# A change to a kernel

A Trainium2 kernel in raw Bass. Each change is traced through the code before it is run; then its result is given, and at the end why.

## The inputs

From the reference program:

~~~python
D_MODEL = 1024
BATCH = 1
SEQ = 256
DEPTH = 2
N_ATTN = (DEPTH + 1) // 2
N_LRU = DEPTH // 2
N_DENSE = (DEPTH + 1) // 2
N_MOE = DEPTH // 2
N_HEADS = 8
HEAD_DIM = D_MODEL // N_HEADS // 2
V_DIM = 2 * HEAD_DIM
Q_BLOCK = 128
SCALE = HEAD_DIM ** -0.5
NEG_INF = -1e30
NUM_BUCKETS = 32
MAX_EXACT = NUM_BUCKETS // 2
MAX_DISTANCE = 128
D_RNN = 1280
N_LRU_BLOCKS = 10
LRU_BLOCK = D_RNN // N_LRU_BLOCKS
CONV_WIDTH = 4
LRU_C = 8.0
D_FF = 2816
N_EXPERTS = 8
TOP_K = 2
D_FF_EXPERT = 3584
NORM_EPS = 1e-6
SUBLN_EPS = 1e-5
kernel_name = "hybrid_diffattn_rglru_moe"
~~~

The reference program's inputs, by name, type and shape:

~~~text
x: float32 [1, 256, 1024]
norm_mix: float32 [2, 1024]
norm_ffn: float32 [2, 1024]
norm_final: float32 [1024]
rel_bias: float32 [32, 8]
attn_w_qkv: float32 [1, 1024, 3072]
attn_w_o: float32 [1, 1024, 1024]
attn_lambda_q1: float32 [1, 64]
attn_lambda_k1: float32 [1, 64]
attn_lambda_q2: float32 [1, 64]
attn_lambda_k2: float32 [1, 64]
attn_subln: float32 [1, 128]
lru_w_in: float32 [1, 1024, 2560]
lru_conv_w: float32 [1, 4, 1280]
lru_conv_b: float32 [1, 1280]
lru_gate_a_w: float32 [1, 10, 128, 128]
lru_gate_a_b: float32 [1, 1280]
lru_gate_x_w: float32 [1, 10, 128, 128]
lru_gate_x_b: float32 [1, 1280]
lru_lambda: float32 [1, 1280]
lru_w_out: float32 [1, 1280, 1024]
ffn_w_gate: float32 [1, 1024, 2816]
ffn_w_up: float32 [1, 1024, 2816]
ffn_w_down: float32 [1, 2816, 1024]
moe_router: float32 [1, 1024, 8]
moe_w_gate: float32 [1, 8, 1024, 3584]
moe_w_up: float32 [1, 8, 1024, 3584]
moe_w_down: float32 [1, 8, 3584, 1024]
~~~

## The kernel

This version passes the check below. Parts that the changes do not touch are left out, as marked.

~~~python
import math
from contextlib import ExitStack
import numpy as np
import concourse.bass as bass
from concourse import mybir
F32 = mybir.dt.float32
F32R = mybir.dt.float32r
BF16 = mybir.dt.bfloat16
I32 = mybir.dt.int32
ALU = mybir.AluOpType
ACT = mybir.ActivationFunctionType
AX_X = mybir.AxisListType.X
P = 128
# ... lines 14 to 19 left out
def build_trunk(nc, x, norm_mix, norm_ffn, norm_final, rel_bias, w_qkv, w_o, lq1, lk1, lq2, lk2, subln,
                w_in, conv_w, conv_b, ga_w, ga_b, gx_w, gx_b, lam_p, w_out,
                f_gate, f_up, f_down, router, m_gate, m_up, m_down, out):
    _, S, D = x.shape
    NB = S // P
    KC = D // P
    HEADS = rel_bias.shape[1]
# ... lines 27 to 30 left out
    LAM_INIT = 0.8 - 0.6 * math.exp(0.0)
# ... lines 32 to 34 left out
    E = m_gate.shape[1]
# ... lines 36 to 46 left out
    PIECE = 2048
# ... lines 48 to 53 left out
    static = []
    wq = w_qkv[0]
    for pair in range(HEADS // 2):
        static += [cols8(wq, 256 * pair), cols8(wq, D + 256 * pair)]
    P_V = len(static)
    for part in range(2):
# ... lines 60 to 93 left out
    XR, WR, HR = 3, 4, 4
# ... lines 95 to 97 left out
    def land_slot(n):
        return XR + n % WR if n < P_MOE else (n - P_MOE) % (XR + WR)
# ... lines 100 to 104 left out
    def half_slot(n):
        return n % HR if n < P_MOE else HALF[(n - P_MOE) % PASS]
# ... lines 107 to 128 left out
    with ExitStack() as ctx:
        def sb(name, shape, dt=F32):
            return ctx.enter_context(nc.sbuf_tensor(name, shape, dt))
        def sem(name):
            return ctx.enter_context(nc.semaphore(name))
        w_ring = sb("w_ring", [P, WR, PIECE])
        w_hi = sb("w_hi", [P, HR, PIECE], F32R)
        w_lo = sb("w_lo", [P, HR, PIECE], F32R)
        xres = sb("xres", [P, NB, D])
        hn = sb("hn", [P, NB, D])
# ... lines 139 to 143 left out
        ident = sb("ident", [P, P])
# ... lines 145 to 150 left out
        ss = small[:, 2:4]
        rstd = small[:, 4:6]
        nt = small[:, 6:8]
        lam_e = small[:, 10:12]
        ntmp = small[:, 12:14]
        sd = small[:, 8:10]
# ... lines 157 to 164 left out
        warm = small[:, 370:375]
# ... lines 166 to 181 left out
        gcol = small[:, 392:392 + 4 * KC]
        ss4 = small[:, 426:430].rearrange("p (b h) -> p b h", b=NB)
        sub_col = small[:, 392 + 4 * KC:393 + 4 * KC]
# ... lines 185 to 192 left out
        qT = work[:, 0:2048].rearrange("p (h t) -> p h t", h=HEADS)
        kT = work[:, 2048:4096].rearrange("p (h t) -> p h t", h=HEADS)
# ... lines 195 to 202 left out
        g_rows = work[0:4 * KC + 1, 10624:10752]
# ... lines 204 to 219 left out
        root_row = hn[:, 1, 0:S]
# ... lines 221 to 234 left out
        pair = work[:, 2240:2368].rearrange("p (b e f) -> p b e f", b=NB, e=E)
# ... lines 236 to 241 left out
        def land(n):
            s = land_slot(n)
            return x_ring[:, s, :] if s < XR else w_ring[:, s - XR, :]
# ... lines 245 to 247 left out
        ps = ctx.enter_context(nc.psum_tensor("ps", [P, 8, 512], F32))
# ... lines 249 to 257 left out
        landed = [sem(f"landed{s}") for s in range(XR + WR)]
        hi_ready, lo_ready, piece_used = sem("hi_ready"), sem("lo_ready"), sem("piece_used")
        in_x, in_table = [sem(f"in_x{b}") for b in range(NB)], sem("in_table")
        in_small, in_gain, in_lru, in_rel, rel_out = (sem("in_small"), sem("in_gain"),
                                                            sem("in_lru"), sem("in_rel"), sem("rel_out"))
        consts, late_consts = sem("consts"), sem("late_consts")
        dve_link, act_link, pool_link = sem("dve_link"), sem("act_link"), sem("pool_link")
        x_ready, sq_ready, var_ready, root_ready, hn_ready = (sem("x_ready"), sem("sq_ready"), sem("var_ready"),
                                                              sem("root_ready"), sem("hn_ready"))
        xt_ps, xt_hi_ok, xt_lo_ok = sem("xt_ps"), sem("xt_hi_ok"), sem("xt_lo_ok")
        prm_ps, prm_ok, rel_row_ok = sem("prm_ps"), sem("prm_ok"), sem("rel_row_ok")
        in_rows, sub_ok, osq_ok = sem("in_rows"), sem("sub_ok"), sem("osq_ok")
        lam_dot, lam_exp, decay_exp, decay_in = sem("lam_dot"), sem("lam_exp"), sem("decay_exp"), sem("decay_in")
        q_out, k_out, v_out_a, v_out_d = sem("q_out"), sem("k_out"), sem("v_out_a"), sem("v_out_d")
# ... lines 272 to 287 left out
        ys_hi, ys_lo, sc_ps, sc_ok, out_done = sem("ys_hi"), sem("ys_lo"), sem("sc_ps"), sem("sc_ok"), sem("out_done")
        member_ok, slot_ps, slot_ok, ys_ok = sem("member_ok"), sem("slot_ps"), sem("slot_ok"), sem("ys_ok")
        slot_link, col_ok, y_done = sem("slot_link"), sem("col_ok"), sem("y_done")
        last_ok = sem("last_ok")
# ... lines 292 to 318 stand in the diff
                if n == P_IN - 3:
                    sp.wait_ge(on_ready, 4)
                    sp.dma_start(gain[:, :], norm_ffn[1:2, :].to_broadcast([P, D])).then_inc(in_gain, 16)
                    sp.dma_start(wga, ga_w[0].rearrange("n d e -> d n e")).then_inc(in_lru, 16)
                    sp.dma_start(wgx, gx_w[0].rearrange("n d e -> d n e")).then_inc(in_lru, 16)
                load(n, static[n])
            sp.wait_ge(y_ok, 4)
# ... lines 326 to 332 stand in the diff
            with nc.sync.If(total > E):
                with nc.sync.Fori(E, total) as p:
                    e = nc.sync.value_load(small[0:1, bass.ds(p + (312 - E), 1)].bitcast(I32), min_val=0,
                                           max_val=E - 1)
                    for j, src in enumerate(expert_pieces(e)):
                        load(P_MOE + j, src, uses=p)
            sp.wait_ge(rows_in_x, total * 16 + (INIT - 16))
# ... lines 340 to 346 stand in the diff
        def _(pool):
            nc.gpsimd.memset(ident[:, :], 0.0).then_inc(pool_link, 1)
            nc.gpsimd.memset(tri[:, :], 0.0).then_inc(pool_link, 1)
            pool.wait_ge(pool_link, 2)
            nc.gpsimd.affine_select(out=ident[:, :], in_=ident[:, :], compare_op=ALU.not_equal, fill=1.0,
                                    base=0, pattern=[[-1, P]], channel_multiplier=1).then_inc(consts, 1)
            with nc.allow_non_contiguous_dma(reason="small parameters"):
# ... lines 354 to 356 left out
                for k, (src, n) in enumerate(rows):
# ... lines 358 to 361 left out
                nc.gpsimd.tensor_scalar(relT, relT, 1.0 / SCALE, None, ALU.mult).then_inc(rel_scaled, 1)
                pool.wait_ge(rel_scaled, 1)
                buckets = [bucket_of(n, BUCKETS, BUCKETS // 2, 128) for n in range(S)]
                single = BUCKETS // 2
                nc.gpsimd.tensor_copy(rel_row[:, P - 1:P - 1 + single], relT[:, 0:single])
                for k in range(single, BUCKETS):
                    n0, n1 = P - 1 + buckets.index(k), P - 1 + S - buckets[::-1].index(k)
                    ins = nc.gpsimd.tensor_copy(rel_row[:, n0:n1], relT[:, k:k + 1].to_broadcast([HEADS, n1 - n0]))
# ... lines 370 to 372 left out
                for k, a in enumerate((lq1, lk1, lq2, lk2)):
                    pool.dma_start(lamv[:, k, :], a[0:1, :].to_broadcast([P, HD])).then_inc(in_small, 16)
                pool.dma_start(rw[:, :, :], router[0].rearrange("(c p) e -> p c e", p=P)).then_inc(in_small, 16)
            pool.wait_ge(rel_out, 16)
            skew = bass.AP(rel_scratch.tensor, 0, [[1, P], [3 * P, HEADS], [1, S]])
# ... lines 378 to 388 left out
            nc.gpsimd.iota(spare_row, pattern=[[1, 1]], base=1 + S, channel_multiplier=1,
# ... lines 390 to 397 left out
            pool.wait_ge(in_gain, 16)
            for k, (b, o) in enumerate(H_PARTS):
                pool.wait_ge(x_ready, 10 + k)
# ... lines 401 to 407 stand in the diff
                pool.wait_ge(slot_ok, p + 2)
                nc.gpsimd.sem_inc(pool_go, 1)
                nc.gpsimd.indirect_dma_start(out=fetched, out_offset=None, in_=h_rows[:, :],
                                             in_offset=bass.IndirectOffsetOnAxis(ap=fetch_rows, axis=0),
                                             ).then_inc(rows_in_h, 16)
            def add_back(p):
# ... lines 414 to 417 left out
                nc.gpsimd.indirect_dma_start(out=x_rows[:, :],
                                             out_offset=bass.IndirectOffsetOnAxis(ap=add_rows, axis=0),
                                             in_=y_rows, in_offset=None, compute_op=ALU.add).then_inc(rows_in_x, 16)
# ... lines 421 to 430 left out
            for half in range(2):
                o = slice(512 * half, 512 * half + 512)
                pool.wait_ge(sc_ok, 1 + 2 * half)
                nc.gpsimd.tensor_tensor(hn[:, 0, o], xres[:, 0, o], gain[:, o], ALU.mult).then_inc(xg_ok, 1)
        @block.scalar
        def _(act):
            links = [0]
            done = [0]
            def copy(out, in_):
                return nc.scalar.activation(out, in_, ACT.Copy)
            def hi_upto(n):
                while done[0] <= n:
                    k = done[0]
                    act.wait_ge(landed[land_slot(k)], 16 * landings(k))
                    if k >= half_back(k):
                        act.wait_ge(piece_used, k - half_back(k) + 1)
# ... lines 447 to 457 stand in the diff
                if t:
                    act.wait_ge(x_ready, 4 * (t - 1) + (2 + 2 * b if t == 3 else 3 + b))
                else:
                    act.wait_ge(in_x[b], 16)
                if (t, b) == (3, 1):
                    act.wait_ge(sq_ready, 2 * t + 1)
                nc.scalar.activation(row_squares if t == 3 else hn[:, b, :], xres[:, b, :], ACT.Square,
                                     accum_out=ss[:, b:b + 1]).then_inc(sq_ready, 1)
            def xt_gain(g, chunks, banks, count):
                for c in chunks:
                    act.wait_ge(xt_ps, count + c + 1)
                    o = 256 * (c // len(banks))
                    nc.scalar.activation(xt_hi[:, c, :], ps[:, banks[c % len(banks)], o:o + 256], ACT.Copy,
                                         scale=gcol[:, g + c:g + c + 1]).then_inc(xt_hi_ok, 1)
            def root(t):
                act.wait_ge(var_ready, t + 1)
                nc.scalar.activation(sd, nt, ACT.Sqrt).then_inc(root_ready, 1)
            def xt_sub(count, banks, c0):
                for j, b in enumerate(banks):
                    act.wait_ge(xt_ps, count + j + 1)
                    nc.scalar.activation(xt_hi[:, c0 + 2 * j:c0 + 2 * j + 2, :].rearrange("p c t -> p (c t)"), ps[:, b, :],
                                         ACT.Copy, scale=sub_col).then_inc(xt_hi_ok, 1)
            def exps(h):
                act.wait_ge(masked, 4 * (h + 1))
                for c in range(2):
                    for b in range(2):
                        seg = ex[:, h % 2, c, 256 * (1 - b):256 + 128 * (1 - b)]
                        k = 2 * c + b
                        nc.scalar.activation(seg, seg, ACT.Exp, bias=mx[:, h % 2, k:k + 1], scale=-1.0,
                                             accum_out=es[:, h % 2, k:k + 1]).then_inc(exp_done, 1)
            def aT_out(h):
                act.wait_ge(t_done, h + 1)
                copy(aT[h], ps[:, 2, 0:384]).then_inc(aT_ok, 1)
            def o_square(j):
# ... lines 492 to 504 stand in the diff
                                     ACT.Sqrt).then_inc(oroot, 1)
            def second_hi(m):
                if m == 0:
# ... lines 508 to 542 stand in the diff
            aT_out(1)
            hi_upto(9)
# ... lines 545 to 551 stand in the diff
            aT_out(3)
            hi_upto(11)
            exps(5)
            aT_out(4)
            hi_upto(12)
            exps(6)
            v_evac(P_V + 1, 0, 6)
            aT_out(5)
            exps(7)
            o_square(0)
            o_square(1)
# ... lines 563 to 568 stand in the diff
            hi_upto(14)
            o_square(2)
            o_square(3)
            head_root(1)
# ... lines 573 to 579 stand in the diff
            hi_upto(P_FFN + 2)
            root(1)
            def aT_split_hi(k, subs):
                act.wait_ge(ft, k + 1)
                b = k % 2
                copy(aT_hi[:, 0:subs, P * b:P * b + P],
                     ps[:, 2 + b, 0:P * subs].rearrange("p (s t) -> p s t", s=subs)).then_inc(fh, 1)
            for i in range(FC + 1):
# ... lines 588 to 593 left out
                act.wait_ge(piece_used, f_gate_at(i) + (1 if last else 2))
                if i == 0:
                    act.wait_ge(rstd_ok, 2)
                for b in range(NB):
                    cols = 256 if last else CW
                    nc.scalar.activation(act_f[:, b, 0:cols], ps[:, b, 0:cols], ACT.Silu,
                                         scale=rstd[:, b:b + 1]).then_inc(fs, 1)
# ... lines 601 to 611 left out
            def recurrence_gates(j):
# ... lines 613 to 625 left out
                for m in range(2):
                    b = 2 * j + m
                    nc.scalar.activation(rt[:, b, :], ra[:, b, :], ACT.Tanh,
                                         scale=decay[:, b:b + 1]).then_inc(t_ok, 1)
# ... lines 630 to 636 left out
            for g in range(2):
                n0, n1 = g * RB // 2, (g + 1) * RB // 2
                nc.scalar.activation(hs[:, n0:n1, :], rt[:, n0:n1, :], ACT.Sqrt, scale=-1.0).then_inc(sqt_ok, 1)
            hi_upto(P_IN + RB - 1)
            for b in range(RB):
                nc.scalar.activation(ra[:, b, :], ra[:, b, :], ACT.Exp, scale=decay2[:, b:b + 1]).then_inc(a_ok, 1)
            act.wait_ge(sqt_ok, 2)
            def gelu(j):
                pair = gate[:, 2 * j:2 * j + 2, :]
                act.wait_ge(gate_raw, j + 1)
                nc.scalar.activation(pair, pair, ACT.Gelu_apprx_tanh).then_inc(gelu_ok, 1)
            def y_high(j):
                act.wait_ge(y_ok, j + 1)
                copy(yT_hi[:, 2 * j:2 * j + 2, :], gate[:, 2 * j:2 * j + 2, :]).then_inc(yh_ok, 1)
# ... lines 651 to 667 left out
            copy(xtf[:, 0:4, 0:P], ps[:, 0, :].rearrange("p (c t) -> p c t", c=4)).then_inc(xtf_a, 1)
            square_sum(3, 0)
            act.wait_ge(xt_ps, 30)
            copy(xtf[:, 0:4, P:S], ps[:, 6, :].rearrange("p (c t) -> p c t", c=4)).then_inc(xtf_a, 1)
# ... lines 672 to 687 left out
            def expert(p, final=False):
# ... lines 689 to 713 left out
                if not isinstance(p, int):
# ... lines 715 to 717 left out
                    nc.scalar.activation(y_rows, ps[:, D0:D0 + 2, :].rearrange("p a n -> p (a n)"), ACT.Copy,
                                         scale=slot_cur[:, 1:2]).then_inc(ys_ok, 1)
# ... lines 720 to 755 left out
            def y_high_rows(half):
                act.wait_ge(y_done, half + 1)
                nc.scalar.activation(y_hi[:, 512 * half:512 * half + 512], ps[:, D0 + half, :], ACT.Copy,
                                     scale=slot_cur[:, 1:2]).then_inc(ys_hi, 1)
            def out_squares(half, b):
                o = slice(512 * half, 512 * half + 512)
                act.wait_ge(sc_ok, NB * half + b + 1)
                nc.scalar.activation(squares[:, b, o], xres[:, b, o], ACT.Square, scale=D ** -0.5,
                                     accum_out=ss4[:, b, half:half + 1]).then_inc(sq_ready, 1)
# ... lines 765 to 771 left out
            act.wait_ge(rstd_ok, 5)
            for half in range(2):
                o = slice(512 * half, 512 * half + 512)
                act.wait_ge(xg_ok, 4 + half)
                nc.scalar.activation(hn[:, 0, o], hn[:, 0, o], ACT.Copy, scale=rstd[:, 0:1]).then_inc(out_ok, 1)
            for half in range(2):
                o = slice(512 * half, 512 * half + 512)
                act.wait_ge(out_ok, half + 1)
                act.dma_start(out[0, 0:P, o], hn[:, 0, o]).then_inc(out_done, 16)
        @block.vector
        def _(dve):
# ... lines 783 to 785 left out
            def link(ins):
                links[0] += 1
                ins.then_inc(dve_link, 1)
                dve.wait_ge(dve_link, links[0])
            def lo_upto(n):
                while done[0] <= n:
                    k = done[0]
                    dve.wait_ge(hi_ready, k + 1)
                    V.tensor_tensor(w_lo[:, half_slot(k), :], land(k), w_hi[:, half_slot(k), :].bitcast(F32),
                                    ALU.subtract).then_inc(lo_ready, 1)
                    done[0] += 1
            def rsqrt(out, var, root_of, tmp, last=None):
                link(V.reciprocal(out, root_of))
                link(V.scalar_tensor_tensor(tmp, out, -0.5, out, ALU.mult, ALU.mult))
                link(V.tensor_tensor(tmp, tmp, var, ALU.mult))
                if last is None:
                    link(V.scalar_tensor_tensor(out, tmp, 1.5, out, ALU.add, ALU.mult))
                else:
                    V.scalar_tensor_tensor(out, tmp, 1.5, out, ALU.add, ALU.mult).then_inc(rstd_ok, 1)
                    dve.wait_ge(rstd_ok, last)
            def variance(t):
                dve.wait_ge(sq_ready, 2 * t + 2)
                V.tensor_scalar(nt, ss, 1.0 / D, 1e-6, ALU.mult, ALU.add).then_inc(var_ready, 1)
            def inverse_root(t):
                dve.wait_ge(var_ready, t + 1)
                dve.wait_ge(root_ready, t + 1)
                rsqrt(rstd, nt, sd, ntmp, t + 1)
            def norm(t, gains):
# ... lines 814 to 816 left out
                for b in range(NB):
                    V.scalar_tensor_tensor(hn[:, b, :], xres[:, b, :], rstd[:, b:b + 1], gain[:, :],
                                           ALU.mult, ALU.mult).then_inc(hn_ready, 1)
            def xt_gain(g, chunks, banks, count):
                for c in chunks:
                    dve.wait_ge(xt_hi_ok, count + c + 1)
                    o = 256 * (c // len(banks))
                    V.scalar_tensor_tensor(xt_lo[:, c, :], ps[:, banks[c % len(banks)], o:o + 256],
                                           gcol[:, g + c:g + c + 1], xt_hi[:, c, :].bitcast(F32),
                                           ALU.mult, ALU.subtract).then_inc(xt_lo_ok, 1)
            def xt_sub(count, banks, c0):
                for j, b in enumerate(banks):
                    dve.wait_ge(xt_hi_ok, count + j + 1)
                    chunks = slice(c0 + 2 * j, c0 + 2 * j + 2)
                    V.scalar_tensor_tensor(xt_lo[:, chunks, :].rearrange("p c t -> p (c t)"), ps[:, b, :], sub_col,
                                           xt_hi[:, chunks, :].rearrange("p c t -> p (c t)").bitcast(F32),
                                           ALU.mult, ALU.subtract).then_inc(xt_lo_ok, 1)
            def mask(h):
# ... lines 835 to 839 left out
                for c in range(2):
                    for b in range(2):
                        n0, n1 = 256 * (1 - b), 256 + 128 * (1 - b)
                        k = 2 * c + b
                        V.tensor_tensor_reduce(out=ex[:, h % 2, c, n0:n1], in0=ps[:, 4 + c, n0:n1],
                                               in1=bias[:, h, P * (b + 1) - 1::-1], scale=-SCALE, scalar=3e38, op0=ALU.add,
                                               op1=ALU.min, accum_out=mx[:, h % 2, k:k + 1]).then_inc(masked, 1)
            def mix(h):
                dve.wait_ge(exp_done, 4 * (h + 1))
                r, e, s, m = er[:, h], ex[:, h % 2], es[:, h % 2], ratio[:, h % 2]
                link(V.reciprocal(r, s))
                link(V.scalar_tensor_tensor(m, s[:, 0:2], neg_lam, r[:, 2:4], ALU.mult, ALU.mult))
# ... lines 852 to 863 stand in the diff
                    return oss[:, i, 8 * k:8 * k + 8]
                def by_head(a):
                    return a.rearrange("p (h b) -> p h b", b=NB)
                link(V.tensor_tensor(by_head(st(3)), inv, inv, ALU.mult))
                for j in range(2):
                    dve.wait_ge(osq_ok, 2 * k + j + 1)
                    link(V.tensor_reduce(st(2)[:, 4 * j:4 * j + 4], o_sq[:, 4 * j:4 * j + 4, :], axis=AX_X, op=ALU.add))
                link(V.scalar_tensor_tensor(st(0), st(2), 1.0 / VD, st(3), ALU.mult, ALU.mult))
                V.tensor_scalar(st(0), st(0), 1e-5, None, ALU.add).then_inc(ovar, 1)
                dve.wait_ge(oroot, k + 1)
                rsqrt(st(2), st(0), st(1), st(3))
                link(V.tensor_tensor(by_head(st(2)), by_head(st(2)), inv, ALU.mult))
                for j in range(2):
                    V.tensor_tensor(o_pair[:, 2 * k + j, :].rearrange("p (n e) -> p n e", n=4),
                                    ps[:, O_BANKS[2 * k + j], :].rearrange("p (n e) -> p n e", n=4),
                                    st(2)[:, 4 * j:4 * j + 4].unsqueeze(2).to_broadcast([P, 4, VD]),
                                    ALU.mult).then_inc(on_ready, 1)
            def add_to_x(bank, b, half):
                xs = xres[:, b, 512 * half:512 * half + 512]
                V.tensor_tensor(xs, xs, ps[:, bank, :], ALU.add).then_inc(x_ready, 1)
            def second_lo(m):
                dve.wait_ge(hi_ready if m else w1_hi, 1 + m)
                V.tensor_tensor(head_cols(w_lo[:, half_slot(1), :], m), head_cols(land(1), m),
# ... lines 887 to 918 stand in the diff
            for k in range(2):
                V.tensor_tensor_reduce(out=lamj, in0=lamv[:, 2 * k, :], in1=lamv[:, 2 * k + 1, :], scale=1.0, scalar=0.0,
                                       op0=ALU.mult, op1=ALU.add, accum_out=lam_e[:, k:k + 1]).then_inc(lam_dot, 1)
                dve.wait_ge(lam_dot, k + 1)
            k_evac(3, 1)
            mask(1)
            dve.wait_ge(lam_exp, 1)
# ... lines 926 to 931 stand in the diff
            dve.wait_ge(prm_ps, 1)
            V.tensor_copy(prm, ps[:, 7, 0:8 * RB]).then_inc(prm_ok, 1)
            dve.wait_ge(prm_ok, 1)
            link(V.tensor_scalar(lt[:, 0, :], lamp, -1.0, None, ALU.mult))
            V.tensor_tensor(lt[:, 0, :], lt[:, 0, :], lamp, ALU.max).then_inc(dl_ok, 1)
            k_evac(5, 2)
# ... lines 938 to 947 stand in the diff
            mask(5)
            mix(4)
            lo_upto(10)
# ... lines 951 to 953 left out
            v_evac(P_V + 1, 0, 7)
# ... lines 955 to 959 left out
            dve.wait_ge(sub_ok, 1)
            xt_sub(8, (4, 5), 0)
            v_evac(P_V + 3, 1, 1)
# ... lines 963 to 967 left out
            dve.wait_ge(piece_used, P_WO + 3)
# ... lines 969 to 973 left out
            dve.wait_ge(piece_used, P_FFN)
# ... lines 975 to 979 left out
            def aT_split_lo(k, subs):
                dve.wait_ge(fh, k + 1)
                b = k % 2
                V.tensor_tensor(aT_lo[:, 0:subs, P * b:P * b + P],
                                ps[:, 2 + b, 0:P * subs].rearrange("p (s t) -> p s t", s=subs),
                                aT_hi[:, 0:subs, P * b:P * b + P].bitcast(F32), ALU.subtract).then_inc(fl, 1)
# ... lines 986 to 999 left out
            for i in range(FC + 1):
# ... lines 1001 to 1009 left out
                dve.wait_ge(piece_used, up_end)
                for b in range(NB):
                    cols = 256 if last else CW
                    dve.wait_ge(fs, 2 * i + b + 1)
                    V.scalar_tensor_tensor(act_f[:, b, 0:cols], ps[:, 2 + b, 0:cols], rstd[:, b:b + 1],
# ... lines 1015 to 1023 left out
            xt_gain(G_MIX1, range(4), L_BANKS, 20)
            dve.wait_ge(piece_used, P_IN)
            add_to_x(7, 1, 1)
            xt_gain(G_MIX1, range(4, 8), L_BANKS, 20)
            variance(2)
            inverse_root(2)
            V.memset(xb[:, :, 0:3], 0.0).then_inc(xb_zero, 1)
# ... lines 1031 to 1040 stand in the diff
            for j in range(RB // 2):
                dve.wait_ge(piece_used, P_IN + j + 1)
                if j:
                    dve.wait_ge(xc_ok, j)
                    times_root(xb[:, :, 3:3 + S], bank_pair(j % 2)).then_inc(xb_ok, 1)
                else:
                    link(V.tensor_tensor(xb[:, 0, 3:3 + S], ps[:, 0, 0:S], root_row, ALU.mult))
                    V.tensor_tensor(xb[:, 1, 3:3 + S], ps[:, 7, 0:S], root_row, ALU.mult).then_inc(xb_ok, 1)
# ... lines 1049 to 1052 left out
                for m in range(2):
                    b = 2 * j + m
                    V.tensor_scalar(xc[:, j % 2, m, :], xb[:, m, 3:3 + S], cvw[:, 3, b:b + 1], cvb[:, b:b + 1],
                                    ALU.mult, ALU.add).then_inc(dve_link, 1)
                links[0] += 2
                dve.wait_ge(dve_link, links[0])
                for tap in range(3):
                    for m in range(2):
                        b = 2 * j + m
                        ins = V.scalar_tensor_tensor(xc[:, j % 2, m, :], xb[:, m, tap:tap + S], cvw[:, tap, b:b + 1],
                                                     xc[:, j % 2, m, :], ALU.mult, ALU.add)
# ... lines 1064 to 1076 left out
            def scans(n0, n1):
                for n in range(n0, n1):
                    V.tensor_tensor_scan(hs[:, n, :], ra[:, n, :], ix[:, n, :], 0.0, ALU.mult,
                                         ALU.add).then_inc(dve_link, 1)
                    links[0] += 1
                dve.wait_ge(dve_link, links[0])
            def y_product(j):
                pair = gate[:, 2 * j:2 * j + 2, :]
                dve.wait_ge(gelu_ok, j + 1)
                V.tensor_tensor(pair, pair, hs[:, 2 * j:2 * j + 2, :], ALU.mult).then_inc(y_ok, 1)
            def y_low(j):
                dve.wait_ge(yh_ok, j + 1)
                V.tensor_tensor(yT_lo[:, 2 * j:2 * j + 2, :], gate[:, 2 * j:2 * j + 2, :],
                                yT_hi[:, 2 * j:2 * j + 2, :].bitcast(F32), ALU.subtract).then_inc(yl_ok, 1)
# ... lines 1091 to 1214 left out
            def expert(p, final=False):
# ... lines 1216 to 1243 left out
                def slots_in(bank, count):
# ... lines 1245 to 1247 left out
                    V.scalar_tensor_tensor(slot_next[:, 0:1], ps[:, bank, 0:1], -1.0, spare, ALU.add,
                                           ALU.add).then_inc(slot_link, 1)
# ... lines 1250 to 1266 left out
                if not final:
                    V.tensor_copy(member[:, :, 1:2], combs[:, :, bass.ds(p + 1, 1)]).then_inc(member_ok, 1)
                    V.tensor_copy(g_cur.unsqueeze(2), slots[:, :, bass.ds(p + 1, 1)]).then_inc(col_ok, 1)
# ... lines 1270 to 1278 left out
                if final:
                    dve.wait_ge(oht_ps, 1)
                    V.tensor_copy(onehotT, ps[:, TB, 0:S]).then_inc(oht_ok, 1)
# ... lines 1282 to 1305 left out
                if not final:
                    for j, b in enumerate((GB + 1, UB + 1)):
                        dve.wait_ge(gat_hi, p * 2 + (2 + j + 1))
                        V.tensor_tensor(xt_lo[:, 4 * j:4 * j + 4, 0:P], ps[:, b, :].rearrange("p (c t) -> p c t", c=4),
                                        xt_hi[:, 4 * j:4 * j + 4, 0:P].bitcast(F32), ALU.subtract).then_inc(gat_lo, 1)
# ... lines 1311 to 1319 left out
            for half in range(2):
                o = slice(512 * half, 512 * half + 512)
                dve.wait_ge(ys_hi, half + 1)
                V.scalar_tensor_tensor(y_lo[:, o], ps[:, D0 + half, :], slot_cur[:, 1:2], y_hi[:, o].bitcast(F32),
                                       ALU.mult, ALU.subtract).then_inc(ys_lo, 1)
                if half == 0:
                    dve.wait_ge(x_back, 16)
                for b in range(NB):
                    dve.wait_ge(sc_ps, NB * half + b + 1)
                    V.tensor_tensor(xres[:, b, o], xres[:, b, o], ps[:, NB * half + b, :], ALU.add).then_inc(sc_ok, 1)
            dve.wait_ge(sq_ready, 2 * 4 + 4)
            V.scalar_tensor_tensor(nt.unsqueeze(2), ss4[:, :, 0:1], 1e-6, ss4[:, :, 1:2], ALU.add,
# ... lines 1332 to 1338 stand in the diff
                                       ALU.mult, ALU.mult).then_inc(hn_ready, 1)
        @block.tensor
        def _(pe):
            T = nc.tensor
            def mm3(acc, xh, xl, wh, wl, start, stop, weights_stay=False):
                terms = ((xh, wh), (xl, wh), (xh, wl))
                for k, (a, b) in enumerate(terms):
                    stationary, moving = (b, a) if weights_stay else (a, b)
                    ins = T.matmul(acc, stationary, moving, start=start and k == 0, stop=stop and k == 2)
                return ins
            def piece(n):
                pe.wait_ge(lo_ready, n + 1)
                return w_hi[:, half_slot(n), :], w_lo[:, half_slot(n), :]
            def project8(n, bank, xt_from=None, each=2):
                wh, wl = (w.rearrange("p (c n) -> p c n", c=KC) for w in piece(n))
                for m in range(2):
                    for c in range(KC):
                        if xt_from is not None and m == 0 and c % each == 0:
                            pe.wait_ge(xt_lo_ok, xt_from + c // each + 1)
                        ins = mm3(ps[:, bank, 256 * m:256 * m + 256], xt_hi[:, c, :], xt_lo[:, c, :],
                                  wh[:, c, P * m:P * m + P], wl[:, c, P * m:P * m + P], c == 0, c == KC - 1, True)
                ins.then_inc(piece_used, 1)
            def project4(n, banks, half, cs=range(4), xt_from=None):
# ... lines 1362 to 1369 left out
                if 3 in cs:
                    ins.then_inc(piece_used, 1)
            def down(n, banks, ah, al, subs, first, last, bank_free=None):
# ... lines 1373 to 1381 left out
                ins.then_inc(piece_used, 1)
            def down_bank(n, bank, k, ah, al, subs, last):
# ... lines 1384 to 1388 left out
                ins.then_inc(piece_used if last else sum_ps, 1)
# ... lines 1390 to 1407 left out
            def keep_warm(bank, n):
                for _ in range(n):
                    T.matmul(ps[:, bank, :], xt_hi[:, 0, 0:P], xt_hi[:, 0:2, :], start=True, stop=True)
            def scores(h):
                if h:
                    pe.wait_ge(masked, 4 * h)
                pe.wait_ge(q_out, h // 2 + 1)
                pe.wait_ge(k_out, h // 2 + 1)
                for c in range(2):
                    rows = slice(HD * c, HD * c + HD)
                    T.matmul(ps[:, 4 + c, 0:256], qT[rows, h, P:S], kT[rows, h, 0:S], start=True, stop=True)
                    ins = T.matmul(ps[:, 4 + c, 256:384], qT[rows, h, 0:P], kT[rows, h, 0:P], start=True, stop=True)
                ins.then_inc(s_done, 1)
            def turn(h):
# ... lines 1422 to 1424 left out
                for k in range(3):
                    ins = T.transpose(ps[:, 2, P * k:P * k + P], ex[:, h % 2, 0, P * k:P * k + P], ident[:, :])
                ins.then_inc(t_done, 1)
            def values(h):
                pe.wait_ge(aT_ok, h + 1)
                e, a = slice(VD * h, VD * h + VD), aT[h]
                bank, o = O_BANKS[h // 2], 256 * (h % 2)
                T.matmul(ps[:, bank, o:o + P], a[:, 256:384], v[:, 0, e], start=True, stop=True)
# ... lines 1433 to 1479 stand in the diff
            turn(0)
            scores(2)
            pe.wait_ge(k_out, 2)
            project8(5, 1)
            turn(1)
            scores(3)
            pe.wait_ge(q_out, 3)
            project8(6, 0)
            turn(2)
            scores(4)
            pe.wait_ge(k_out, 3)
            project8(7, 1)
# ... lines 1492 to 1500 left out
            pe.wait_ge(q_out, 4)
            pe.wait_ge(k_out, 4)
            project4(P_V + 2, (0, 1), 0, range(2))
            pe.wait_ge(v_out_a, 1)
            pe.wait_ge(v_out_d, 1)
# ... lines 1506 to 1515 left out
            pe.wait_ge(v_out_a, 2)
            pe.wait_ge(v_out_d, 2)
# ... lines 1518 to 1527 left out
            for b, bank in enumerate((6, 7)):
# ... lines 1529 to 1535 left out
                else:
                    ins.then_inc(piece_used, 1)
# ... lines 1538 to 1543 left out
            def narrow(n, banks, cs=range(KC)):
# ... lines 1545 to 1550 left out
                if KC - 1 in cs:
                    ins.then_inc(piece_used, 1)
# ... lines 1553 to 1856 left out
~~~

## The check

Each version is built for the chip and then run in the instruction-level simulator with its race detector on. The run must end, and the outputs must be finite and agree with the reference within bounds. A version can fail by a data race, a semaphore race, a deadlock, NaN or inf, wrong values, a read of memory that it has not written, or a refusal by the build. The simulator fills memory that was never written with NaN and refuses most reads of bytes that still belong to an earlier tile.

## Change 1, to the kernel above

~~~diff
--- before.py
+++ after.py
@@ -292,27 +292,28 @@
         rows_in_h, rows_in_x, x_back = sem("rows_in_h"), sem("rows_in_x"), sem("x_back")
         pool_go = sem("pool_go")
         xg_ok, out_ok = sem("xg_ok"), sem("out_ok")
-        hn_b1 = sem("hn_b1")
+        root0_ps, in_g1 = sem("root0_ps"), sem("in_g1")
         w1_hi, w1_lo = sem("w1_hi"), sem("w1_lo")
         sroot_ps, sroot_ok = sem("sroot_ps"), sem("sroot_ok")
         root_ps, gate_raw, ixs_ok = sem("root_ps"), sem("gate_raw"), sem("ixs_ok")
-        in_w0, w0_hi, w0_lo, rel_scaled = sem("in_w0"), sem("w0_hi"), sem("w0_lo"), sem("rel_scaled")
+        in_w0 = [sem(f"in_w0_{k}") for k in range(2)]
+        w0_hi, w0_lo, rel_scaled = sem("w0_hi"), sem("w0_lo"), sem("rel_scaled")
         in_g, g_ps, gcol_ok, rw_ok = sem("in_g"), sem("g_ps"), sem("gcol_ok"), sem("rw_ok")
         sum_ps, rstd_ok, hcol_lo = sem("sum_ps"), sem("rstd_ok"), sem("hcol_lo")
         INIT = 32
+        W0_PARTS = ((0, 2), (2, 4), (4, 8))
         block = ctx.enter_context(nc.Block())
         @block.sync
         def _(sp):
-            for b in range(NB):
-                sp.dma_start(xres[:, b, :], x[0, b * P:(b + 1) * P, :]).then_inc(in_x[b], 16)
+            sp.dma_start(xres[:, 0, :], x[0, 0:P, :]).then_inc(in_x[0], 16)
             def load(n, src, uses=0):
                 if n >= WR:
                     sp.wait_ge(lo_ready, uses * PASS + (n - land_back(n) + 1))
                 dst = land(n)[:, 0:src.shape[1] * src.shape[2]]
                 sp.dma_start(dst.rearrange("p (c n) -> p c n", c=src.shape[1]), src).then_inc(landed[land_slot(n)], 16)
-            for part in range(2):
-                sp.dma_start(land(0)[:, 1024 * part:1024 * part + 1024].rearrange("p (c n) -> p c n", c=4),
-                             static[0][:, 4 * part:4 * part + 4, :]).then_inc(landed[land_slot(0)] if part else in_w0, 16)
+            for part, (c0, c1) in enumerate(W0_PARTS):
+                sp.dma_start(land(0)[:, 256 * c0:256 * c1].rearrange("p (c n) -> p c n", c=c1 - c0),
+                             static[0][:, c0:c1, :]).then_inc(landed[land_slot(0)] if part == 2 else in_w0[part], 16)
             for n in range(1, WR):
                 load(n, static[n])
             for n in range(WR, P_MOE):
@@ -326,7 +327,7 @@
             with nc.sync.Fori(0, E) as p:
                 for j, src in enumerate(expert_pieces(p)):
                     load(P_MOE + j, src, uses=p)
-            sp.wait_ge(hn_ready, 3)
+            sp.wait_ge(hn_ready, 2)
             sp.dma_start(gain[:, :], norm_final.rearrange("(a n) -> a n", a=1).to_broadcast([P, D])).then_inc(in_gain, 16)
             sp.wait_ge(route_ok, 1)
             total = nc.sync.value_load(passes.bitcast(I32), min_val=E, max_val=E + XP)
@@ -340,7 +341,7 @@
             sp.dma_start(xres[:, :, :], x_rows[0:S, :].rearrange("(b p) n -> p b n", p=P)).then_inc(x_back, 16)
             for half in range(2):
                 o = slice(512 * half, 512 * half + 512)
-                sp.wait_ge(hn_ready, 4 + half)
+                sp.wait_ge(hn_ready, 3 + half)
                 sp.dma_start(out[0, P:S, o], hn[:, 1, o]).then_inc(out_done, 16)
             sp.wait_ge(out_done, 16 * 2 * NB)
         @block.gpsimd
@@ -401,7 +402,7 @@
                 nc.gpsimd.tensor_tensor(hn[:, b, o], xres[:, b, o], gain[:, o], ALU.mult).then_inc(xg_ok, 1)
             pool.dma_start(x_rows[0:S, :].rearrange("(b p) n -> p b n", p=P), xres[:, :, :]).then_inc(rows_in_x, 16)
             pool.dma_start(x_rows[S:S + P, :], xres[:, 0, :]).then_inc(rows_in_x, 16)
-            pool.wait_ge(hn_ready, 3)
+            pool.wait_ge(hn_ready, 2)
             pool.dma_start(h_rows[0:S, :].rearrange("(b p) n -> p b n", p=P), hn[:, :, :]).then_inc(rows_in_h, 16)
             pool.dma_start(h_rows[S:S + P, :], hn[:, 0, :]).then_inc(rows_in_h, 16)
             def fetch(p):
@@ -447,11 +448,7 @@
                     copy(w_hi[:, half_slot(k), :], land(k)).then_inc(hi_ready, 1)
                     done[0] += 1
             def square_sums(t):
-                if t:
-                    nc.scalar.activation(warm[:, t:t + 1], nt[:, 0:1], ACT.Sqrt)
-                else:
-                    act.wait_ge(consts, 1)
-                    nc.scalar.activation(warm[:, 0:1], ident[:, 0:1], ACT.Sqrt)
+                nc.scalar.activation(warm[:, t:t + 1], nt[:, 0:1], ACT.Sqrt)
                 for b in range(NB):
                     square_sum(t, b)
             def square_sum(t, b):
@@ -492,13 +489,11 @@
                 act.wait_ge(o_done, 2 * j + 2)
                 nc.scalar.activation(o_sq[:, 4 * (j % 2):4 * (j % 2) + 4, :].rearrange("p n e -> p (n e)"),
                                      ps[:, O_BANKS[j], :], ACT.Square).then_inc(osq_ok, 1)
-            def q_evac(n, k):
+            def v_evac(n, part, bank):
+                act.wait_ge(rstd_ok, 1)
                 act.wait_ge(piece_used, n + 1)
-                copy(qT[:, 2 * k:2 * k + 2, :], ps[:, 0:2, 0:256] if k == 0 else
-                     ps[:, 0, :].rearrange("p (h t) -> p h t", h=2)).then_inc(q_out, 1)
-            def v_evac(n, part, bank):
-                act.wait_ge(piece_used, n + 1)
-                copy(v[:, 0, 512 * part:512 * part + 512], ps[:, bank, :]).then_inc(v_out_a, 1)
+                nc.scalar.activation(v[:, 0, 512 * part:512 * part + 512], ps[:, bank, :], ACT.Copy,
+                                     scale=rstd[:, 0:1]).then_inc(v_out_a, 1)
             def head_root(k):
                 act.wait_ge(ovar, k + 1)
                 nc.scalar.activation(oss[:, 1, 8 * k:8 * k + 8], oss[:, 0, 8 * k:8 * k + 8],
@@ -508,35 +503,37 @@
                     act.wait_ge(landed[land_slot(1)], 16)
                 copy(head_cols(w_hi[:, half_slot(1), :], m), head_cols(land(1), m)).then_inc(hi_ready if m else w1_hi, 1)
             def first_hi(part):
-                o = slice(1024 * part, 1024 * part + 1024)
-                act.wait_ge(landed[land_slot(0)] if part else in_w0, 16)
-                copy(w_hi[:, half_slot(0), o], land(0)[:, o]).then_inc(hi_ready if part else w0_hi, 1)
-            for k, a in enumerate((norm_mix, norm_ffn)):
-                act.dma_start(g_rows[2 * KC * k:2 * KC * k + 2 * KC, :],
-                              a.rearrange("t (c p) -> (t c) p", p=P)).then_inc(in_g, 16)
-            act.dma_start(g_rows[4 * KC:4 * KC + 1, :], subln[0:1, :]).then_inc(in_g, 16)
-            square_sums(0)
-            root(0)
+                o = slice(256 * W0_PARTS[part][0], 256 * W0_PARTS[part][1])
+                act.wait_ge(landed[land_slot(0)] if part == 2 else in_w0[part], 16)
+                copy(w_hi[:, half_slot(0), o], land(0)[:, o]).then_inc(hi_ready if part == 2 else w0_hi, 1)
+            act.dma_start(g_rows[0:2 * KC, :], norm_mix.rearrange("t (c p) -> (t c) p", p=P)).then_inc(in_g, 16)
+            act.dma_start(xres[:, 1, :], x[0, P:S, :]).then_inc(in_x[1], 16)
+            act.dma_start(g_rows[2 * KC:4 * KC, :], norm_ffn.rearrange("t (c p) -> (t c) p", p=P)).then_inc(in_g1, 16)
+            act.dma_start(g_rows[4 * KC:4 * KC + 1, :], subln[0:1, :]).then_inc(in_g1, 16)
+            act.wait_ge(consts, 1)
+            nc.scalar.activation(warm[:, 0:1], ident[:, 0:1], ACT.Sqrt)
+            square_sum(0, 0)
+            act.wait_ge(gcol_ok, 1)
+            xt_gain(0, range(1), range(KC), 0)
             first_hi(0)
-            act.wait_ge(gcol_ok, 1)
-            xt_gain(0, range(4), range(KC), 0)
+            xt_gain(0, range(1, 2), range(KC), 0)
             first_hi(1)
+            xt_gain(0, range(2, 4), range(KC), 0)
+            first_hi(2)
             done[0] = 1
             xt_gain(0, range(4, KC), range(KC), 0)
             second_hi(0)
+            root(0)
             second_hi(1)
             done[0] = 2
             hi_upto(3)
-            q_evac(0, 0)
             hi_upto(5)
-            q_evac(2, 1)
             hi_upto(6)
             exps(0)
             act.wait_ge(lam_dot, 2)
             nc.scalar.activation(lam_e, lam_e, ACT.Exp).then_inc(lam_exp, 1)
             hi_upto(7)
             exps(1)
-            q_evac(4, 2)
             aT_out(0)
             hi_upto(8)
             exps(2)
@@ -545,7 +542,6 @@
             exps(3)
             act.wait_ge(dl_ok, 1)
             nc.scalar.activation(lt[:, 1, :], lt[:, 0, :], ACT.Exp, scale=-1.0).then_inc(de_ok, 1)
-            q_evac(6, 3)
             aT_out(2)
             hi_upto(10)
             exps(4)
@@ -563,6 +559,7 @@
             hi_upto(13)
             aT_out(6)
             head_root(0)
+            act.wait_ge(sub_ok, 1)
             xt_sub(8, (4, 5), 0)
             aT_out(7)
             v_evac(P_V + 3, 1, 0)
@@ -573,7 +570,7 @@
             hi_upto(15)
             xt_sub(10, (2, 5), 4)
             hi_upto(P_FFN + 1)
-            act.wait_ge(gcol_ok, 1)
+            act.wait_ge(gcol_ok, 2)
             xt_gain(G_FFN0, range(4), X_BANKS, 12)
             square_sums(1)
             xt_gain(G_FFN0, range(4, 8), X_BANKS, 12)
@@ -852,12 +849,20 @@
                 V.scalar_tensor_tensor(e[:, 0, 0:256], e[:, 1, 0:256], m[:, 1:2], e[:, 0, 0:256], ALU.mult, ALU.add)
                 V.scalar_tensor_tensor(e[:, 0, 256:384], e[:, 1, 256:384], m[:, 0:1], e[:, 0, 256:384],
                                        ALU.mult, ALU.add).then_inc(probs, 1)
+            def times_root(out, pair):
+                return V.tensor_tensor(out, pair, root_row.unsqueeze(1).to_broadcast([P, 2, S]), ALU.mult)
+            def bank_pair(bank):
+                return ps[:, bank, :].rearrange("p (n t) -> p n t", n=2)
             def k_evac(n, k):
                 dve.wait_ge(piece_used, n + 1)
-                V.tensor_copy(kT[:, 2 * k:2 * k + 2, :], ps[:, 1 if k else 2, :].rearrange("p (h t) -> p h t", h=2)).then_inc(k_out, 1)
+                times_root(kT[:, 2 * k:2 * k + 2, :], bank_pair(1 if k else 2)).then_inc(k_out, 1)
+            def q_evac(n, k):
+                dve.wait_ge(piece_used, n + 1)
+                times_root(qT[:, 2 * k:2 * k + 2, :], bank_pair(6 if k == 1 else 0) if k else ps[:, 0:2, 0:256]).then_inc(q_out, 1)
             def v_evac(n, part, bank):
                 dve.wait_ge(piece_used, n + 1)
-                V.tensor_copy(v[:, 1, 512 * part:512 * part + 512], ps[:, bank, :]).then_inc(v_out_d, 1)
+                V.tensor_scalar(v[:, 1, 512 * part:512 * part + 512], ps[:, bank, :], rstd[:, 1:2], None,
+                                ALU.mult).then_inc(v_out_d, 1)
             def head_norm(k):
                 inv = er[:, 4 * k:4 * k + 4, 0:2]
                 def st(i):
@@ -887,32 +892,39 @@
                                 head_cols(w_hi[:, half_slot(1), :].bitcast(F32), m),
                                 ALU.subtract).then_inc(lo_ready if m else w1_lo, 1)
             def first_lo(part):
-                o = slice(1024 * part, 1024 * part + 1024)
-                dve.wait_ge(hi_ready if part else w0_hi, 1)
+                o = slice(256 * W0_PARTS[part][0], 256 * W0_PARTS[part][1])
+                dve.wait_ge(hi_ready if part == 2 else w0_hi, 1 if part == 2 else part + 1)
                 V.tensor_tensor(w_lo[:, half_slot(0), o], land(0)[:, o], w_hi[:, half_slot(0), o].bitcast(F32),
-                                ALU.subtract).then_inc(lo_ready if part else w0_lo, 1)
+                                ALU.subtract).then_inc(lo_ready if part == 2 else w0_lo, 1)
             dve.wait_ge(g_ps, 1)
-            V.tensor_copy(gcol, ps[:, 6, 0:4 * KC]).then_inc(gcol_ok, 1)
-            V.tensor_scalar(sub_col, ps[:, 6, 4 * KC:4 * KC + 1], 1.0 - LAM_INIT, None, ALU.mult).then_inc(sub_ok, 1)
-            dve.wait_ge(sq_ready, 2)
-            V.tensor_scalar(nt, ss, 1.0 / D, 1e-6, ALU.mult, ALU.add).then_inc(var_ready, 1)
-            dve.wait_ge(var_ready, 1)
-            dve.wait_ge(root_ready, 1)
-            rsqrt(rstd, nt, sd, ntmp, 1)
-            V.tensor_scalar(hn[:, 0, :], xres[:, 0, :], rstd[:, 0:1], None, ALU.mult).then_inc(hn_ready, 1)
-            V.tensor_scalar(hn[:, 1, :], xres[:, 1, :], rstd[:, 1:2], None, ALU.mult).then_inc(hn_b1, 1)
+            V.tensor_copy(gcol[:, 0:2 * KC], ps[:, 7, 256:256 + 2 * KC]).then_inc(gcol_ok, 1)
+            dve.wait_ge(in_x[1], 16)
+            V.tensor_tensor_reduce(out=hn[:, 1, :], in0=xres[:, 1, :], in1=xres[:, 1, :], scale=1.0, scalar=0.0,
+                                   op0=ALU.mult, op1=ALU.add, accum_out=ss[:, 1:2]).then_inc(sq_ready, 1)
+            dve.wait_ge(gcol_ok, 1)
+            xt_gain(0, range(1), range(KC), 0)
             first_lo(0)
-            dve.wait_ge(gcol_ok, 1)
-            xt_gain(0, range(4), range(KC), 0)
+            xt_gain(0, range(1, 2), range(KC), 0)
             first_lo(1)
+            xt_gain(0, range(2, 4), range(KC), 0)
+            first_lo(2)
             done[0] = 1
             xt_gain(0, range(4, KC), range(KC), 0)
+            variance(0)
             second_lo(0)
+            inverse_root(0)
             second_lo(1)
             done[0] = 2
+            dve.wait_ge(root0_ps, 1)
+            link(V.tensor_copy(root_row, ps[:, 3, 0:S]))
+            q_evac(0, 0)
+            dve.wait_ge(g_ps, 2)
+            V.tensor_copy(gcol[:, 2 * KC:4 * KC], ps[:, 7, 2 * KC:4 * KC]).then_inc(gcol_ok, 1)
+            V.tensor_scalar(sub_col, ps[:, 7, 4 * KC:4 * KC + 1], 1.0 - LAM_INIT, None, ALU.mult).then_inc(sub_ok, 1)
             lo_upto(3)
             k_evac(1, 0)
             lo_upto(4)
+            q_evac(2, 1)
             mask(0)
             lo_upto(5)
             dve.wait_ge(in_small, 16 * 5)
@@ -926,6 +938,7 @@
             link(V.scalar_tensor_tensor(neg_lam, lam_e[:, 1:2], -LAM_INIT, lam_e[:, 0:1], ALU.add, ALU.subtract))
             mix(0)
             lo_upto(6)
+            q_evac(4, 2)
             mask(2)
             mix(1)
             lo_upto(7)
@@ -938,10 +951,11 @@
             mask(3)
             mix(2)
             lo_upto(8)
+            q_evac(6, 3)
             mask(4)
             mix(3)
             lo_upto(9)
-            dve.wait_ge(gcol_ok, 1)
+            dve.wait_ge(gcol_ok, 2)
             V.tensor_tensor(rw[:, :, :], rw[:, :, :], gcol[:, G_FFN1:G_FFN1 + KC].unsqueeze(2).to_broadcast([P, KC, E]),
                             ALU.mult).then_inc(rw_ok, 1)
             k_evac(7, 3)
@@ -1031,10 +1045,6 @@
             dve.wait_ge(root_ps, 1)
             link(V.tensor_copy(root_row, ps[:, ROOTS, 0:S]))
             dve.wait_ge(xb_zero, 1)
-            def times_root(out, pair):
-                return V.tensor_tensor(out, pair, root_row.unsqueeze(1).to_broadcast([P, 2, S]), ALU.mult)
-            def bank_pair(bank):
-                return ps[:, bank, :].rearrange("p (n t) -> p n t", n=2)
             def gate_value(j):
                 dve.wait_ge(piece_used, P_IN + RB // 2 + j + 1)
                 times_root(gate[:, 2 * j:2 * j + 2, :], bank_pair(GATE_BANKS[j])).then_inc(gate_raw, 1)
@@ -1332,7 +1342,7 @@
                                    ALU.add).then_inc(var_ready, 1)
             inverse_root(4)
             dve.wait_ge(in_gain, 32)
-            dve.wait_ge(hn_ready, 3)
+            dve.wait_ge(hn_ready, 2)
             for half in range(2):
                 o = slice(512 * half, 512 * half + 512)
                 V.scalar_tensor_tensor(hn[:, 1, o], xres[:, 1, o], rstd[:, 1:2], gain[:, o],
@@ -1433,47 +1443,53 @@
                 T.matmul(ps[:, bank, o + P:o + 2 * P], a[:, 0:128], v[:, 0, e], start=True, stop=False)
                 T.matmul(ps[:, bank, o + P:o + 2 * P], a[:, 128:256], v[:, 1, e], start=False, stop=True).then_inc(o_done, 1)
             pe.wait_ge(consts, 1)
-            for _ in range(10):
-                T.matmul(ps[:, 0, 0:P], ident[:, :], ident[:, :], start=True, stop=True)
-            pe.wait_ge(in_g, 48)
-            T.transpose(ps[:, 6, 0:4 * KC + 1], g_rows, ident[0:4 * KC + 1, 0:4 * KC + 1]).then_inc(g_ps, 1)
-            for _ in range(8):
+            for _ in range(11):
                 T.matmul(ps[:, 0, 0:P], ident[:, :], ident[:, :], start=True, stop=True)
             for b in range(NB):
-                pe.wait_ge(hn_b1 if b else hn_ready, 1)
-                if b == 0:
-                    pe.wait_ge(sub_ok, 1)
+                pe.wait_ge(in_x[b], 16)
                 for c in range(KC):
-                    ins = T.transpose(ps[:, c, P * b:P * b + P], hn[:, b, P * c:P * c + P], ident[:, :])
+                    ins = T.transpose(ps[:, c, P * b:P * b + P], xres[:, b, P * c:P * c + P], ident[:, :])
                     if b == NB - 1:
                         ins.then_inc(xt_ps, 1)
-            pe.wait_ge(w0_lo, 1)
-            for half in range(2):
-                if half:
+                if b == 0:
+                    pe.wait_ge(in_g, 16)
+                    T.transpose(ps[:, 7, 256:256 + 2 * KC], g_rows[0:2 * KC, :], ident[0:2 * KC, 0:2 * KC]).then_inc(g_ps, 1)
+            for _ in range(4):
+                T.matmul(ps[:, 6, 256:256 + P], ident[:, :], ident[:, :], start=True, stop=True)
+            for part, (c0, c1) in enumerate(W0_PARTS):
+                if part == 2:
                     pe.wait_ge(lo_ready, 1)
+                else:
+                    pe.wait_ge(w0_lo, part + 1)
                 for m in range(2):
-                    for c in range(4 * half, 4 * half + 4):
+                    for c in range(c0, c1):
                         if m == 0:
                             pe.wait_ge(xt_lo_ok, c + 1)
                         o = slice(256 * c + P * m, 256 * c + P * m + P)
                         ins = mm3(ps[:, m, 0:256], xt_hi[:, c, :], xt_lo[:, c, :], w_hi[:, half_slot(0), o],
                                   w_lo[:, half_slot(0), o], c == 0, c == KC - 1, True)
             ins.then_inc(piece_used, 1)
+            pe.wait_ge(in_g1, 32)
+            pe.wait_ge(gcol_ok, 1)
+            T.transpose(ps[:, 7, 0:4 * KC + 1], g_rows, ident[0:4 * KC + 1, 0:4 * KC + 1]).then_inc(g_ps, 1)
             pe.wait_ge(w1_lo, 1)
             for m in range(2):
                 if m:
+                    pe.wait_ge(rstd_ok, 1)
+                    for b in range(NB):
+                        ins = T.matmul(ps[:, 3, P * b:P * b + P], rstd[:, b:b + 1].to_broadcast([P, P]), ident[:, :],
+                                       start=True, stop=True)
+                    ins.then_inc(root0_ps, 1)
                     pe.wait_ge(lo_ready, 2)
                 wh, wl = (head_cols(w[:, half_slot(1), :], m) for w in (w_hi, w_lo))
                 for c in range(KC):
                     ins = mm3(ps[:, 2, 256 * m:256 * m + 256], xt_hi[:, c, :], xt_lo[:, c, :], wh[:, c, :], wl[:, c, :],
                               c == 0, c == KC - 1, True)
             ins.then_inc(piece_used, 1)
-            pe.wait_ge(q_out, 1)
-            project8(2, 0)
+            project8(2, 6)
             scores(0)
             project8(3, 1)
             scores(1)
-            pe.wait_ge(q_out, 2)
             project8(4, 0)
             pe.wait_ge(in_rows, 16 * 8)
             T.transpose(ps[:, 7, 0:8 * RB], rows_in[0:8 * RB, :], ident[0:8 * RB, 0:8 * RB]).then_inc(prm_ps, 1)
~~~

### Trace

1. Hunks in diff order.
- Semaphores: `hn_b1` goes; `root0_ps` and `in_g1` come; `in_w0` becomes two semaphores; `W0_PARTS` = chunks 0-1, 2-3, 4-7.
- SP: loads only `xres[:,0]`; piece 0 lands in three parts.
- `hn_ready` thresholds fall by one in SP, Pool and DVE.
- ACT: `square_sums` loses its t=0 arm; `q_evac` leaves ACT; `v_evac` scales by `rstd[:,0:1]`; `first_hi` has three parts; ACT issues the `xres[:,1]` DMA and split `g_rows` DMAs; waits on `sub_ok` and `gcol_ok` 2.
- DVE: `times_root` and `bank_pair` move up; `k_evac`, `q_evac` and `v_evac` apply the norm; a squares reduction goes into `hn[:,1]`; `gcol` arrives in two halves from bank 7; `root_row` comes from bank 3.
- PE: transposes raw `xres`; first gain transpose to `ps[:,7,256:272]`; four warm matmuls in `ps[:,6,256:384]`; second gain transpose to bank 7; root matmuls to bank 3; `project8(2, 6)`; two `q_out` waits go.

2. Do the `hn_ready` counts agree? One increment (the old `hn[:,0]` scaling) is removed. The two increments of ACT's `full_row` now reach 2 rather than 3, and the final halves reach 3 and 4, matched by `sp.wait_ge(hn_ready, 3 + half)`. Closed.

3. Piece 0. Parts cover columns 0:512, 512:1024 and 1024:2048. Each DMA has its own semaphore: `in_w0[0]`, `in_w0[1]`, `landed[land_slot(0)]`. ACT raises `w0_hi` to 1, then 2, then `hi_ready` to 1. DVE waits `part + 1` for parts 0 and 1 and `hi_ready` 1 for part 2. PE waits `w0_lo` 1, 2, then `lo_ready` 1. The landing count of the slot is still one 16. Closed.

4. Statistics. `square_sum(0, 0)` raises `sq_ready` once from ACT. The DVE reduction of `xres[:,1]`, after `in_x[1]`, raises it once more. `variance(0)` waits for 2, so both are needed. ACT's next increments are gated by later `x_ready` counts, so no other increment can meet that wait. `ss[:,0]` and `ss[:,1]` each have one writer. Closed.

5. Can the root exchange lock? DVE: `variance(0)`, `second_lo(0)` (needs `w1_hi`), `inverse_root(0)`. ACT: `second_hi(0)`, `root(0)` (needs `var_ready` 1), `second_hi(1)`. PE: m=0 after `w1_lo`, then `rstd_ok` 1, root matmuls, `lo_ready` 2. DVE reaches `root0_ps` after `second_lo(1)`. Every supplier precedes its waiter. Closed.

6. Gains. `in_g` counts one DMA (16) and `in_g1` two (32), matching the PE waits. The first transpose yields 16 columns, copied to `gcol[:, 0:16]`. The second covers all 33 rows, and columns 16:32 and 32 are taken. DVE waits `g_ps` 2 after `q_evac(0, 0)`, which needs `piece_used` 1; PE has raised that before the second transpose. FFN users wait `gcol_ok` 2. Closed.

7. Values. `rstd[:, b:b + 1].to_broadcast([P, P])` as stationary operand against `ident` gives rstd of token n in column n on every partition. `times_root` multiplies q and k along tokens; `v_evac` scales tokens on partitions, block 0 on ACT and block 1 on DVE. Raw x times gain times rstd is the norm, so all three projections agree. Closed.

8. Does `root_row = hn[:, 1, 0:S]` collide with junk squares? DVE writes the squares first, and `variance(0)` waits on their completion. ACT overwrites `hn[:,1]` in `square_sums(1)` only after `x_ready` 4, which DVE raises after its q and k evacuations. Closed.

9. Attention banks. `q_evac(0,0)` reads banks 0 and 1; `project8(3,1)` and `project8(4,0)` follow `scores(0)`, which waits `q_out` 1. `project8(2,6)` follows all eight `xt_lo_ok`. `q_evac(2,1)` reads bank 6, and `scores(2)` waits `q_out` 2. `q_evac(4,2)` needs `piece_used` 5: project 4 needs `masked` 4 through `scores(1)`, raised earlier by DVE. `q_evac(6,3)` needs 7: project 6 needs `q_out` 3 and, through `scores(3)`, `masked` 12, both earlier in DVE order. No cycle.

10. Bank 7 near the start. After the b=0 transposes PE issues `T.transpose(ps[:, 7, 256:256 + 2 * KC], ...).then_inc(g_ps, 1)`. DVE then runs `V.tensor_copy(gcol[:, 0:2 * KC], ps[:, 7, 256:256 + 2 * KC])`. PE meanwhile needs only `in_x[1]` before b=1, whose last trip (c=7) writes `ps[:, 7, 128:256]`. Is that write ordered after the DVE read? The next PE wait on `gcol_ok` stands much later, before the second gain transpose; the `xt_lo_ok` waits also follow the c=7 write. The removed `pe.wait_ge(sub_ok, 1)` held the old transposes behind the gain read. Nothing printed replaces it here.

11. The bytes are disjoint: 128:256 against 256:272. Does that close it? The Trainium skill's PSUM page says a TensorE write and a VectorE read of one bank and quadrant at the same time collide even at disjoint columns, and that guarding goes by bank and quadrant. Both accesses span all 128 partitions of bank 7. The suspicion stays open; seven transposes lie between in time, but no semaphore does.

12. Bank 6. Four warm matmuls write `ps[:, 6, 256:384]` after the last transpose into bank 6 has raised `xt_ps` to 7. ACT reads `ps[:, 6, 0:256]` for chunk 6 after only `xt_ps` 7, and DVE follows on `xt_hi_ok`. No wait places those reads after the warm matmuls. In time ACT comes late, behind six chunks and three weight copies, so overlap is unlikely, but again the same bank is unordered between two engines.

13. Remaining operands: the 16-row transpose uses a matching 16 by 16 identity, the 33-row one a 33 by 33 identity; both start at partition 0 and write 4-byte PSUM. `V.tensor_scalar` with `rstd[:,1:2]` takes one PSUM tensor input. `times_root` pairs PSUM with SBUF. All are legal.

14. Weighing: counts, values and progress close. What is left is two same-bank pairs between engines: bank 7 (PE b=1, c=7 against the first gain copy), met first, then bank 6 (warm matmuls against chunk 6). Their bytes differ and the usual timing separates them, so a detector that looks only at bytes or actual overlap would let them through. One that orders PSUM by bank would stop at bank 7. The forecast is a PSUM bank conflict, with real doubt.

Verdict before the run: it fails with a data race (chance of passing: 46 in 100).

### Result

The version failed with a data race.

~~~text
PsumBankConflict: PSUM bank conflict (core 0): DVE READ(ps) and the earlier PE WRITE(ps) both use PSUM bank 7, partitions 0-31, and nothing orders them: the earlier instruction is PE instruction #28 and engine DVE is only synchronized with PE instructions through #20.
Prior Instruction I-3680 :  PE Matmult out=[dt.float32@ps_set+3712:[[4096, 128], [1, 128]]] in=[dt.float32@ident_set:[[128, 128], [1, 128]], dt.float32@xres_set+1920:[[2048, 128], [1, 128]]] start_tensor_calc=True stop_tensor_calc=True is_transpose=True tile_size=(128, 128) tile_position=(0, 0)  update:S[xt_ps]++1
Current Instruction I-2194 : DVE TensorCopy wait:S[g_ps]>=1 out=[dt.float32@small_set+392:[[466, 128], [1, 16]]] in=[dt.float32@ps_set+3840:[[4096, 128], [1, 16]]]  update:S[gcol_ok]++1
~~~

## Trying a fix

Steps 10 and 11 found it: PE #28, the b=1, c=7 transpose into bank 7, is unordered with DVE's gain copy, which `g_ps` orders only behind #20. PE needs `gcol_ok` 1 first. Step 12's bank 6 slip needs the warm matmuls finished before their bank is read.

~~~diff
--- before.py
+++ after.py
@@ -1449,6 +1449,8 @@
                 pe.wait_ge(in_x[b], 16)
                 for c in range(KC):
+                    if b == NB - 1 and c == KC - 1:
+                        pe.wait_ge(gcol_ok, 1)
                     ins = T.transpose(ps[:, c, P * b:P * b + P], xres[:, b, P * c:P * c + P], ident[:, :])
-                    if b == NB - 1:
+                    if b == NB - 1 and c < KC - 1:
                         ins.then_inc(xt_ps, 1)
                 if b == 0:
@@ -1456,5 +1458,6 @@
                     T.transpose(ps[:, 7, 256:256 + 2 * KC], g_rows[0:2 * KC, :], ident[0:2 * KC, 0:2 * KC]).then_inc(g_ps, 1)
             for _ in range(4):
-                T.matmul(ps[:, 6, 256:256 + P], ident[:, :], ident[:, :], start=True, stop=True)
+                ins = T.matmul(ps[:, 7, 256:256 + P], ident[:, :], ident[:, :], start=True, stop=True)
+            ins.then_inc(xt_ps, 1)
             for part, (c0, c1) in enumerate(W0_PARTS):
                 if part == 2:
~~~

The gain copy needs only `g_ps` 1, so the new wait adds no cycle and orders bank 7. The warm matmuls move to bank 7, where the gains are already consumed, and the last one raises `xt_ps` to 8, so chunk 7 is read after them. The total stays eight, leaving later counts intact. The remaining risk is a bank or ordering fault in left-out lines or later in the changed attention schedule that this early stop hid. Chance of passing: 80 in 100.

The patched version passed the check.

The run confirms that the two hunks together pass; neither was tested alone, bank 6 was never reported, and the patched version was not run on a chip. The patch cures the fault. It gives up an overlap: the c=7 transpose waits for the gain copy, and chunk 7's read also waits for the four warm matmuls. The `gcol_ok` wait could also stand before the whole b=1 loop, with more order than needed.

## Why change 1 failed

The message's rule is that accesses by two engines to one PSUM bank and quadrant must be ordered. The Trainium skill's page on PSUM says to guard by bank and quadrant, not by address.

In the earlier kernel the gain read was from bank 6, and `pe.wait_ge(sub_ok, 1)` held PE's hn transposes until after it.

On a chip, the skill page gives `PSUM_COLLISION`, with wrong data, if the two overlap in time. Seven transposes stand between the signal and the write, so whether they overlap is not run.

The trace in hindsight. Step 10 decided it, and step 11 applied the bank-and-quadrant rule; both hold. Recounted: seven b=1 transposes do precede c=7, and the columns 128:256 and 256:272 are disjoint.

The result settles step 14's doubt: this checker orders two engines' PSUM accesses by bank and quadrant, not by bytes or by actual overlap. Step 12's second pair is unordered by the same rule, but the first run stopped earlier, so no run reported it. The patched version moves the warm matmuls to bank 7 and lets the last of them raise `xt_ps` to 8, so chunk 7 is read after them and the bank 6 pair is gone.

To carry over. When a change puts a PSUM access into a bank, list the accesses, reads and writes alike, that other engines make to the same bank and quadrant, and look for an order between each pair, even where the columns are disjoint. When a wait is removed, list every read it had been holding back writes for.
